# A change to a kernel

A Trainium2 kernel in raw Bass. Each change is traced through the code before it is run; then its result is given, and at the end why.

## The inputs

From the reference program:

~~~python
D_MODEL = 1024
BATCH = 1
SEQ = 256
DEPTH = 2
CHUNK = 64
D_MIX = D_MODEL
D_SSM = D_MIX // 2
SSM_GROUP_DIM = 16
SSM_GROUPS = D_SSM // SSM_GROUP_DIM
SSM_STATE = 64
D_ATTN = D_MIX - D_SSM
HEAD_DIM = 64
N_HEADS = D_ATTN // HEAD_DIM
N_KV_HEADS = 2
GQA_GROUP = N_HEADS // N_KV_HEADS
WINDOW = 128
WINDOW_CHUNKS = WINDOW // CHUNK
D_IN = D_SSM + D_ATTN + 2 * N_KV_HEADS * HEAD_DIM
D_FF = 2816
N_EXPERTS = 8
TOP_K = 2
D_FF_EXPERT = 3584
MOE_BLOCK = 128
N_DENSE = (DEPTH + 1) // 2
N_MOE = DEPTH // 2
RMS_EPS = 1e-6
NEG_INF = -1e30
kernel_name = "hybrid_s5_swa_sink_moe_adaln_trunk"
~~~

The reference program's inputs, by name, type and shape:

~~~text
x: float32 [1, 256, 1024]
c: float32 [1, 1024]
norm_mix_g: float32 [2, 1024]
norm_ffn_g: float32 [2, 1024]
w_ada: float32 [2, 1024, 6144]
b_ada: float32 [2, 6144]
w_in: float32 [2, 1024, 1280]
ssm_lam_re: float32 [2, 32, 64]
ssm_lam_im: float32 [2, 32, 64]
ssm_b_re: float32 [2, 32, 64, 16]
ssm_b_im: float32 [2, 32, 64, 16]
ssm_c_re: float32 [2, 32, 16, 64]
ssm_c_im: float32 [2, 32, 16, 64]
ssm_d: float32 [2, 512]
ssm_log_step: float32 [2, 32]
ssm_w_glu: float32 [2, 512, 512]
attn_sinks: float32 [2, 8]
out_norm_ssm_g: float32 [2, 512]
out_norm_attn_g: float32 [2, 512]
w_out: float32 [2, 1024, 1024]
ffn_w_gate: float32 [1, 1024, 2816]
ffn_w_up: float32 [1, 1024, 2816]
ffn_w_down: float32 [1, 2816, 1024]
moe_w_router: float32 [1, 1024, 8]
moe_w_gate: float32 [1, 8, 1024, 3584]
moe_w_up: float32 [1, 8, 1024, 3584]
moe_w_down: float32 [1, 8, 3584, 1024]
final_norm_g: float32 [1024]
~~~

## The kernel

This version passes the check below. Parts that the changes do not touch are left out, as marked.

~~~python
import math
from contextlib import ExitStack
import concourse.bass as bass
from concourse import mybir
F32 = mybir.dt.float32
F32R = mybir.dt.float32r
I32 = mybir.dt.int32
ALU = mybir.AluOpType
ACT = mybir.ActivationFunctionType
AX = mybir.AxisListType.X
P = 128
D = 1024
KC = D // P
T = 256
TT = T // P
DEPTH = 2
# ... lines 17 to 21 left out
HPK = HEADS // KVH
# ... lines 23 to 25 left out
FT = D_FF // P
E, F_E = 8, 3584
FE_T = F_E // P
FG = F_E // 512
CAP = P
JOBS = E * (T // CAP)
# ... lines 32 to 37 left out
SLOTS = 7
UNIT = 1024
SPLITS = 4
# ... lines 41 to 48 left out
N_PRM = _at
# ... lines 50 to 54 left out
N_CST = _at
SH_M, SC_M, G_M, SH_F, SC_F, G_F = range(6)
def build(nc, x, small, prm, bc, cst, w_ada, b_ada, w_in, w_glu, w_out, w_gate, w_up, w_down,
          moe_gate, moe_up, moe_down, final_g, out):
    with ExitStack() as ctx:
        sem = lambda name: ctx.enter_context(nc.semaphore(name))
        at = [(nc.sbuf_base + 63) // 64 * 64]
        def place(name, shape, dt=F32, offset=None):
            size = 4
            for n in shape[1:]:
                size *= n
            if offset is None:
                offset = at[0]
                at[0] += (size + 63) // 64 * 64
            return nc.alloc_sbuf_tensor_at(name, shape, dt, offset=offset)
# ... lines 70 to 73 left out
        ring = place("ring", [P, SLOTS, 2048])
# ... lines 75 to 77 left out
        xs = place("xs", [P, TT, D])
        xn = place("xn", [P, TT, D])
        r_hT = region(8192)
        hT = place("hT", [P, KC, T], offset=r_hT)
        gate_m = place("gate_m", [P, D])
        gate_f = place("gate_f", [P, D])
        k_st = place("k_st", [P, N_CST])
        prms = place("prms", [P, DEPTH, N_PRM])
# ... lines 86 to 89 left out
        gate_f1 = place("gate_f1", [P, D], offset=r_wide)
# ... lines 91 to 129 left out
        hT_hi = place("hT_hi", [P, KC, T], F32R, offset=r_blk + FT * T * 4)
        hT_lo = place("hT_lo", [P, KC, T], F32R, offset=r_hT)
        sil = place("sil", [P, 2 * T], offset=r_blk + FT * T * 4 + 8192)
        w_hi = [place(f"w_hi{i}", [P, UNIT], F32R, offset=r_split + 8192 * i) for i in range(SPLITS)]
        w_lo = [place(f"w_lo{i}", [P, UNIT], F32R, offset=r_split + 8192 * i + 4096) for i in range(SPLITS)]
# ... lines 135 to 141 left out
        e_sil = place("e_sil", [P, 512], offset=r_tab + 59392)
        sel = place("sel", [P, TT, CAP], offset=r_tab + 61440)
        selT = place("selT", [P, TT, P], offset=r_tab + 62464)
        r_acc = region(8192)
# ... lines 146 to 152 stand in the diff
        idx = place("idx", [P, TT, 8], mybir.dt.uint32)
        idx_f = place("idx_f", [P, TT, 8])
        g1 = place("g1", [P, TT])
        g2 = place("g2", [P, TT])
        oh1 = place("oh1", [P, TT, E])
        oh2 = place("oh2", [P, TT, E])
        chosen = place("chosen", [P, TT, JOBS + 1])
        rank = place("rank", [P, TT, JOBS + 1])
        gate_of = place("gate_of", [P, TT, JOBS + 1])
# ... lines 162 to 164 left out
        ps = ctx.enter_context(nc.psum_tensor("ps", [P, 8, 512], F32))
# ... lines 166 to 170 left out
        def const(name):
            a, b = CST[name]
            return k_st[:, a:b]
# ... lines 174 to 181 left out
        loaded = [sem(f"slot{i}_loaded") for i in range(SLOTS)]
        c_in, small_in, x_in, bc_in, gbias_in, fg_in, stored = (
            sem(n) for n in ("c_in", "small_in", "x_in", "bc_in", "gbias_in", "fg_in", "stored"))
        c_silu, c_spread = sem("c_silu"), sem("c_spread")
        mod_psum, mod_taken, mod_summed, mod_mix, mod_ffn = (
            sem(n) for n in ("mod_psum", "mod_taken", "mod_summed", "mod_mix", "mod_ffn"))
        x_updated, squares, variance, deviation, normed = (
            sem(n) for n in ("x_updated", "squares", "variance", "deviation", "normed"))
        turned, hT_dve, hT_act = sem("turned"), sem("hT_dve"), sem("hT_act")
        projected, proj_out = sem("projected"), sem("proj_out")
        sv_step, sv_angle, sv_trig, sv_ready = (sem(n) for n in ("sv_step", "sv_angle", "sv_trig", "sv_ready"))
        table0, table0_sin, table0_cos, table1 = (sem(n) for n in ("table0", "table0_sin", "table0_cos", "table1"))
        matrices, bu_psum, bu_used, scanned, rotated = (
            sem(n) for n in ("matrices", "bu_psum", "bu_used", "scanned", "rotated"))
        y_psum, y_skip, y_gelu = sem("y_psum"), sem("y_skip"), sem("y_gelu")
        glu_psum, glu_sig, ssm_sq, attn_sq, ss_psum = (
            sem(n) for n in ("glu_psum", "glu_sig", "ssm_sq", "attn_sq", "ss_psum"))
        kz_zero = sem("kz_zero")
        scores, shifted, exps, probs, probs_T, pT_act, pv_psum = (
            sem(n) for n in ("scores", "shifted", "exps", "probs", "probs_T", "pT_act", "pv_psum"))
        head_var, head_dev, head_ready = sem("head_var"), sem("head_dev"), sem("head_ready")
        out_psum, hT_high, hT_split, gu_silu, gu_out, down_psum = (
            sem(n) for n in ("out_psum", "hT_high", "hT_split", "gu_silu", "gu_out", "down_psum"))
        logits, diff, diff_e, picked, rank_psum, routed = (
            sem(n) for n in ("logits", "diff", "diff_e", "picked", "rank_psum", "routed"))
        e_high, e_low, e_free = sem("e_high"), sem("e_low"), sem("e_free")
        e_silu, e_prod, e_turned, eT_high, eT_ready = (
# ... lines 209 to 215 stand in the diff
            done = [0]
            def link(ins):
                done[0] += 1
                ins.then_inc(s, 1)
                eng.wait_ge(s, done[0])
# ... lines 221 to 224 left out
        ON_DVE = [(0, cg) for cg in range(5, 12)] + [(1, cg) for cg in range(12)]
        MODS = [(0, cg) for cg in range(12)] + [(1, cg) for cg in range(12)]
        def of_dve(l, cg):
            return KC - 2 if l == 0 and cg < 10 else KC
        def stream_mod(l, cg):
            for half in range(2):
                if (l, cg) in ON_DVE and (half == 0 or of_dve(l, cg) == KC):
                    used = (mod_summed, ON_DVE.index((l, cg)) + 1)
                else:
                    used = (mod_psum, MODS.index((l, cg)) + 1)
                stream.append((cols(w_ada[l], 4 * half, 4, 512 * cg, 512), (4, 512), used))
# ... lines 236 to 245 left out
        at_mod, at_in, at_glu, at_out, at_gu, at_down = {}, {}, {}, {}, {}, {}
        for l in range(DEPTH):
# ... lines 248 to 263 left out
            if l == 0:
                for g in range(GG):
                    at_gu[g] = len(stream)
                    for i, w in enumerate((w_gate, w_up)):
                        stream.append((cols(w[0], 0, KC, 256 * g, 256), (KC, 256), (e_low, 4 * g + 2 * i + 2)))
                    if g < GU_MODS:
                        stream_mod(*FFN_MODS[g])
                for n in range(GG):
                    at_down[n] = len(stream)
                    stream.append((cols(w_down[0], 2 * n, 2, 0, D), (2, D), (down_psum, n + 1 + n // (GG - 1))))
                    if n in DOWN_MODS:
                        stream_mod(*FFN_MODS[GU_MODS + DOWN_MODS.index(n)])
        U0 = 4 * GG
        base = len(stream)
        def slot(n, shape):
            return ring[:, n % SLOTS, :].rearrange("p (a b) -> p a b", a=shape[0])
        def chunk(eng, n):
            eng.wait_ge(loaded[n % SLOTS], 16 * (n // SLOTS + 1))
            return slot(n, stream[n][1])
        assert PER_JOB % SLOTS == 0 and UPJ % SPLITS == 0 and U0 % SPLITS == 0 and len(FFN_MODS) == GU_MODS + len(DOWN_MODS)
        turns = PER_JOB // SLOTS
        def loaded_by(job, k):
            return 16 * ((base + k) // SLOTS + 1) + 16 * turns * job
        block = ctx.enter_context(nc.Block())
# ... lines 288 to 295 stand in the diff
                    s, v = stream[n - SLOTS][2]
                    sp.wait_ge(s, v)
                sp.dma_start(slot(n, shape), src).then_inc(loaded[n % SLOTS], 16)
            for n in range(base):
                load(n)
                if n == 3:
                    sp.dma_start(xs[:], x[0].rearrange("(t p) d -> p t d", p=P)).then_inc(x_in, 16)
            def load_job(job, expert, first=False):
                def expert_cols(w, k0, kn, c0, cn):
                    return w[bass.ds(expert, 1)].rearrange("a (k p) n -> p (a k) n", p=P)[:, k0:k0 + kn, c0:c0 + cn]
                for k in range(PER_JOB):
                    if k < 4 * FG:
                        w = (moe_gate, moe_up)[k // 2 % 2][0]
                        src, shape = expert_cols(w, 4 * (k % 2), 4, 512 * (k // 4), 512), (4, 512)
                    else:
                        src, shape = expert_cols(moe_down[0], 2 * (k - 4 * FG), 2, 0, D), (2, D)
                    if first and k < SLOTS:
                        sp.wait_ge(*stream[base + k - SLOTS][2])
                    else:
                        sp.wait_ge(e_low, U0 + UPJ * job + 2 * (k - SLOTS + 1))
                    sp.dma_start(slot(base + k, shape), src).then_inc(loaded[(base + k) % SLOTS], 16)
# ... lines 317 to 319 left out
            sp.wait_ge(routed, 1)
# ... lines 321 to 326 left out
            for t in range(TT):
                sp.wait_ge(normed, 2 * 4 + t + 1)
                sp.dma_start(out[0, P * t:P * t + P, :], xn[:, t, :]).then_inc(stored, 16)
            sp.wait_ge(stored, 16 * TT)
# ... lines 331 to 354 left out
        def _(pool):
# ... lines 356 to 360 left out
            def load_gate(dst, src, s):
                pool.dma_start(dst[:], src.partition_broadcast(P)).then_inc(s, 16)
            def make_matrices(l):
                pool.wait_ge(bc_in, 16 * (l + 1))
                pool.wait_ge(small_in, 32)
# ... lines 366 to 391 left out
            def turn_back(l, j):
# ... lines 393 to 408 left out
                nc.gpsimd.tensor_tensor(im, im, st_t[j % 2][:], ALU.add).then_inc(rotated, 1)
# ... lines 410 to 420 left out
            pool.wait_ge(x_updated, 2)
# ... lines 422 to 424 left out
            pool.wait_ge(out_psum, 5)
            pool.wait_ge(mod_psum, 9)
# ... lines 427 to 435 left out
            pool.wait_ge(x_updated, 6)
            load_gate(gate_m, final_g, fg_in)
        @block.scalar
        def _(act):
            link = chain(act, act_step)
            A = nc.scalar.activation
            def norm(n):
                for t in range(TT):
                    act.wait_ge(x_updated, 2 * (n - 1) + t + 1) if n else act.wait_ge(x_in, 16)
                    if n == 2:
                        act.wait_ge(table1, 1)
                    A(xn[:, t, :], xs[:, t, :], ACT.Square, accum_out=sq_sum[:, t:t + 1]).then_inc(squares, 1)
                    act.wait_ge(variance, 2 * n + t + 1)
                    A(rstd[:, t:t + 1], rstd[:, t:t + 1], ACT.Sqrt).then_inc(deviation, 1)
            def modulate(n):
                which = n % 2
                act.wait_ge((mod_mix, mod_ffn)[which], n // 2 + 1)
                act.wait_ge(turned, 4 * (n + 1))
# ... lines 454 to 459 stand in the diff
            a, b = PRM["log_step"]
            A(sv["step"][:], prms[:, :, a:b], ACT.Exp).then_inc(sv_step, 1)
            act.wait_ge(sv_angle, 1)
# ... lines 463 to 466 left out
            for l in range(DEPTH):
# ... lines 468 to 473 left out
                for n, (kind, which) in enumerate(UNITS):
                    act.wait_ge(projected, 12 * l + n + 1)
                    if kind == "u":
                        nc.scalar.copy(uT[:, which, :], ps[:, 7, 0:T]).then_inc(proj_out, 1)
                    elif kind == "q":
                        nc.scalar.mul(qT[:, which, :], ps[:, 7, 0:T], HD ** -0.5).then_inc(proj_out, 1)
                    elif kind == "k":
                        act.wait_ge(kz_zero, l + 1)
                        link(nc.scalar.copy(kz[0:HD, 0, :], ps[0:HD, 7, 0:T]))
                        nc.scalar.copy(kz[HD:P, 1, :], ps[HD:P, 7, 0:T]).then_inc(proj_out, 1)
                    else:
                        nc.scalar.copy(vt[:, which, :], ps[:, 7, 0:P]).then_inc(proj_out, 1)
# ... lines 486 to 499 left out
                for t in range(TT):
                    act.wait_ge(probs_T, 2 * l + t + 1)
                    nc.scalar.copy(pT[:, t, :, :].rearrange("p h n -> p (h n)"),
                                   ps[:, 2 + 2 * t:4 + 2 * t, :].rearrange("p b n -> p (b n)")).then_inc(pT_act, 1)
# ... lines 504 to 528 stand in the diff
            act.wait_ge(diff, 1)
            A(g2[:], g2[:], ACT.Exp).then_inc(diff_e, 1)
            act.wait_ge(routed, 1)
            more = act.value_load(over[0:1, 0:1], min_val=0, max_val=1)
            def gathered_high(job):
                for h in range(2):
                    act.wait_ge(hg_mod, 2 * job + h + 1)
# ... lines 536 to 547 stand in the diff
                    for u in (2 * k, 2 * k + 1):
                        act.wait_ge(e_free, U0 + UPJ * job + u + 1)
# ... lines 550 to 555 stand in the diff
                        nc.scalar.copy(selT[:].rearrange("p t n -> p (t n)"), ps[:, 4, 0:T]).then_inc(selT_ready, 1)
                    g = (k - 5) // 4
                    if (k - 5) % 4 == 0 and 0 <= g < FG:
                        act.wait_ge(e_free, U0 + UPJ * job + SPLITS + 2 * (4 * g + 4))
                        act.wait_ge(e_prod, FG * job + g)
                        A(e_sil[:], ps[:, g % 2, :], ACT.Silu).then_inc(e_silu, 1)
                    g = (k - 10) // 4
                    if (k - 10) % 4 == 0 and 0 <= g < FG:
                        act.wait_ge(e_turned, FG * job + g + 1)
                        nc.scalar.copy(eT_hi[:, 4 * g:4 * g + 4, :].rearrange("p f n -> p (f n)"),
# ... lines 566 to 572 stand in the diff
                    act_job(job)
                products_out(JOBS)
            with act.Else():
                products_out(E)
            norm(4)
        @block.vector
        def _(dve):
            link = chain(dve, dve_step)
            V = nc.vector
            TTo, TS, STT = V.tensor_tensor, V.tensor_scalar, V.scalar_tensor_tensor
            def norm_tile(n, t):
                one = slice(t, t + 1)
                dve.wait_ge(squares, 2 * n + t + 1)
                TS(rstd[:, one], sq_sum[:, one], 1.0 / D, EPS, ALU.mult, ALU.add).then_inc(variance, 1)
                dve.wait_ge(deviation, 2 * n + t + 1)
                link(V.reciprocal(rstd[:, one], rstd[:, one]))
                if n < 4:
                    TS(xn[:, t, :], xs[:, t, :], rstd[:, one], None, ALU.mult).then_inc(normed, 1)
                else:
                    dve.wait_ge(fg_in, 16)
                    STT(xn[:, t, :], xs[:, t, :], rstd[:, one], gate_m[:], ALU.mult, ALU.mult).then_inc(normed, 1)
# ... lines 594 to 596 left out
            def take(l, cg):
                m = MODS.index((l, cg))
                dve.wait_ge(mod_psum, m + 1)
                bank = ps[:, mod_bank(m), :]
                if cg // 2 in (G_M, G_F):
                    dve.wait_ge(gbias_in, 32 if l == 0 else 64)
                    dst = (gate_m if cg // 2 == G_M else (gate_f, gate_f1)[l])[:, 512 * (cg % 2):512 * (cg % 2) + 512]
                    ins = TTo(dst, dst, bank, ALU.add)
                else:
                    if m:
                        dve.wait_ge(mod_taken, m)
                    if (l, cg) in ON_DVE:
                        ins = V.tensor_copy(mod_raw[:, 4 * cg:4 * cg + 4], bank[:, 0:4])
                    for i in () if (l, cg) in ON_DVE else range(4):
                        ins = V.tensor_tensor_reduce(mod_diag[:, i, :], bank[:, P * i:P * i + P], ident, 1.0, 0.0,
                                                     ALU.mult, ALU.add, mod_raw[:, 4 * cg + i:4 * cg + i + 1])
# ... lines 613 to 624 stand in the diff
                    else:
                        STT(part, w, c_act[:, k:k + 1], part, ALU.mult, ALU.add).then_inc(mod_summed, 1)
            def finish_mod(l, which):
                dve.wait_ge(mod_taken, 12 * l + (4 if which == 0 else 10))
# ... lines 629 to 631 left out
                link(TTo(mod_s[:, which, :], raw[:, shift, :], b[:, shift, :], ALU.add))
                link(STT(mod_a[:, which, :], raw[:, scale, :], 1.0, b[:, scale, :], ALU.add, ALU.add))
# ... lines 634 to 636 left out
            def modulate(n):
                which = n % 2
                dve.wait_ge(turned, 4 * n + 2)
                for kc in range(4):
                    TS(hT[:, kc, :], ps[:, 2 + kc // 2, 256 * (kc % 2):256 * (kc % 2) + 256],
                       mod_a[:, which, kc:kc + 1], mod_s[:, which, kc:kc + 1], ALU.mult, ALU.add).then_inc(hT_dve, 1)
            def state_scalars():
                a, b = PRM["lam_re"]
                lre = prms[:, :, a:b]
# ... lines 646 to 681 left out
            V.tensor_copy(c_wide[:], c_act[:].unsqueeze(2).to_broadcast([P, KC, P])).then_inc(c_spread, 1)
            dve.wait_ge(small_in, 32)
# ... lines 684 to 687 left out
            for l in range(DEPTH):
                if l == 0:
                    take(0, 0)
                    first_columns(V, 0, link, range(6, 7), tab_t[0]).then_inc(table0, 1)
# ... lines 692 to 695 left out
                if l == 0:
                    dve.wait_ge(table0, 1)
                    double(V, 0, 7, "cos", link, tab_t[0]).then_inc(table0_cos, 1)
# ... lines 699 to 702 left out
                def skip(u):
                    dve.wait_ge(y_psum, 8 * l + 2 * u + 2)
                    d0 = PRM["d_skip"][0] + u
                    STT(yT[:, u, :], uT[:, u, :], prms[:, l, d0:d0 + 1], ps[:, Y_BANK[u % 2], 0:T],
                        ALU.mult, ALU.add).then_inc(y_skip, 1)
                for j in range(8):
# ... lines 709 to 717 left out
                    link(TTo(zr, zr, rot_a[:], ALU.add))
# ... lines 719 to 721 left out
                    link(TTo(zi, zi, rot_b[:], ALU.subtract))
                    for q in range(2):
                        decay = sv["dec"][:, l, 2 * j + q:2 * j + q + 1].to_broadcast([P, T])
                        for v in (zr, zi):
                            ins = V.tensor_tensor_scan(v[:, q, :], decay, v[:, q, :], 0.0, ALU.mult, ALU.add)
                    if l:
                        link(ins)
                        ins = TTo(st_t[j % 2][:], zi, cs, ALU.mult)
                    ins.then_inc(scanned, 1)
# ... lines 731 to 738 stand in the diff
                if l == 0:
                    take(0, 8)
                    take(0, 9)
# ... lines 742 to 744 left out
                V.tensor_reduce(s_max[HD:P, 0, :], banks(HD, P, 2), AX, ALU.max)
                V.tensor_reduce(s_max[0:HD, 0, :], banks(0, HD, 2)[:, :, 0:CH], AX, ALU.max)
                link(V.tensor_reduce(s_max[:, 1, :], banks(0, P, 4), AX, ALU.max))
                sinks = par(l, "sinks").unsqueeze(1).to_broadcast([P, TT, HEADS])
                link(TTo(s_max[:], s_max[:], sinks, ALU.max))
                link(TTo(sinks_e[:], sinks, s_max[:], ALU.subtract))
                skip(3)
                for t in range(TT):
                    dve.wait_ge(rotated, 8 * l + 7 + t)
                    if t == 0:
                        V.memset(sc[0:HD, 0, :, CH:P], NEG)
                    for p0, p1, kn in ((0, HD, CH), (HD, P, P)) if t == 0 else ((0, P, P),):
                        ins = TTo(sc[p0:p1, t, :, 0:kn], banks(p0, p1, 2 + 2 * t)[:, :, 0:kn],
                                  s_max[p0:p1, t, :].unsqueeze(2).to_broadcast([p1 - p0, HEADS, kn]), ALU.subtract)
# ... lines 759 to 777 left out
                for b in range(2):
                    src = ps[:, 6 + b, :].rearrange("p (c j n) -> p j c n", c=2, j=HPK)
# ... lines 780 to 785 left out
                for u in range(UT):
                    g0 = PRM["g_attn"][0] + u
                    ins = TS(yT[:, UT + u, :], yT[:, UT + u, :], prms[:, l, g0:g0 + 1], None, ALU.mult)
                ins.then_inc(attn_sq, 1)
                dve.wait_ge(ss_psum, 2 * (l + 1))
                TS(head_ss[:, 0:2], ps[:, 4, 0:2], 1.0 / D_SSM, EPS, ALU.mult, ALU.add)
                TS(head_ss[:, 2:4], ps[:, 5, 0:2], 1.0 / D_SSM, EPS, ALU.mult, ALU.add).then_inc(head_var, 1)
                dve.wait_ge(head_dev, l + 1)
                V.reciprocal(head_rs[:], head_rs[:]).then_inc(head_ready, 1)
                dve.wait_ge(head_ready, l + 1)
                def join(t, n, bank, rs):
                    part = slice(512 * n, 512 * n + 512)
                    link(STT(resid[:, n, :], ps[:, bank, :], head_rs[:, rs:rs + 1], gate_m[:, part],
                             ALU.mult, ALU.mult))
                    return TTo(xs[:, t, part], xs[:, t, part], resid[:, n, :], ALU.add)
                for n in range(2):
                    for t in range(TT):
                        dve.wait_ge(out_psum, 5 * l + (1, 1, 2, 3)[2 * n + t])
                        link(join(t, n, 2 * n + t, t))
                for t in range(TT):
                    dve.wait_ge(out_psum, 5 * l + 4 + t)
# ... lines 807 to 825 stand in the diff
                                take(*FFN_MODS[g - 2])
                        if g:
                            product(g - 1)
                    product(GG - 1)
                    for i in range(GU_MODS, len(FFN_MODS)):
                        sum_mod(*FFN_MODS[i], range(KC))
                        if i > GU_MODS:
                            take(*FFN_MODS[i - 1])
                    take(*FFN_MODS[-1])
                    finish_mod(1, 0)
                    finish_mod(1, 1)
                    for t in range(TT):
                        dve.wait_ge(down_psum, GG + t)
                        for n in range(2):
                            bank = (6, 7, 0, 1)[2 * t + n]
                            part = slice(512 * n, 512 * n + 512)
                            link(TTo(resid[:, n, :], ps[:, bank, :], gate_f[:, part], ALU.mult))
                            ins = TTo(xs[:, t, part], xs[:, t, part], resid[:, n, :], ALU.add)
                            if n == 0:
                                link(ins)
                        ins.then_inc(x_updated, 1)
# ... lines 847 to 855 left out
            TTo(g2[:], top[:, :, 1], top[:, :, 0], ALU.subtract).then_inc(diff, 1)
# ... lines 857 to 863 left out
            TTo(chosen[:, :, 2 * E:], oh1[:, :, 0:1], oh2[:, :, 0:1], ALU.add).then_inc(picked, 1)
# ... lines 865 to 874 left out
            V.tensor_copy(rank[:, :, 0:E], r)
            TS(rank[:, :, E:2 * E], r, -float(CAP), None, ALU.add)
            V.tensor_copy(rank[:, :, 2 * E:], r[:, :, 0:1])
            link(V.tensor_reduce(over_f[:], ps[:, 7, 16:16 + E], AX, ALU.max))
# ... lines 879 to 885 left out
            def gathered_mod(job):
                for kc in range(KC):
                    if kc % 4 == 0:
                        dve.wait_ge(gathered, 2 * job + kc // 4 + 1)
                    TS(hg[:, kc, :], ps[:, 2 * (kc // 4), P * (kc % 4):P * (kc % 4) + P],
                       mod_a[:, 1, kc:kc + 1], mod_s[:, 1, kc:kc + 1], ALU.mult, ALU.add).then_inc(
                           hg_mod if kc % 4 == 3 else dve_job, 1)
            def gathered_low(job):
                for h in range(2):
                    dve.wait_ge(hg_high, 2 * job + h + 1)
# ... lines 896 to 921 stand in the diff
                    if (k - 5) % 4 == 0 and 0 <= g < FG:
                        dve.wait_ge(e_silu, FG * job + g + 1)
                        TTo(e_act[:, 512 * g:512 * g + 512], e_sil[:], ps[:, 2 + g % 2, :], ALU.mult).then_inc(e_prod, 1)
                    g = (k - 10) // 4
                    if (k - 10) % 4 == 0 and 0 <= g < FG:
                        dve.wait_ge(eT_high, FG * job + g + 1)
                        hi = eT_hi[:, 4 * g:4 * g + 4, :].rearrange("p f n -> p (f n)").bitcast(F32)
                        TTo(eT_lo[:, 4 * g:4 * g + 4, :].rearrange("p f n -> p (f n)"), ps[:, 4 + g % 2, :], hi,
                            ALU.subtract).then_inc(eT_ready, 1)
                    if k == 31:
                        dve.wait_ge(sel_turned, job + 1)
                        choose(job + 1)
                    if k == 37:
# ... lines 935 to 953 stand in the diff
            M = nc.tensor.matmul
            def mod_wide(l, cg):
                m = MODS.index((l, cg))
                if m >= 4:
                    pe.wait_ge(mod_taken, m)
                for half in range(2):
                    w = chunk(pe, at_mod[l, cg] + half)
                    for k in range(4):
                        ins = M(ps[:, mod_bank(m), :], c_wide[:, 4 * half + k, :], w[:, k, :],
                                start=(half == 0 and k == 0), stop=(half == 1 and k == 3))
                ins.then_inc(mod_psum, 1)
            def mod_ones(l, cg):
# ... lines 966 to 972 stand in the diff
                    ins = M(ps[:, mod_bank(m), :], ones, part, start=True, stop=not rest)
                    for k, w in rest:
                        ins = M(ps[:, mod_bank(m), :], c_wide[:, k, :], w, start=False, stop=(k == KC - 1))
                else:
                    for i in range(4):
                        c = slice(P * i, P * i + P)
                        ins = M(ps[:, mod_bank(m), i:i + 1], part[:, c], ones[:, 0:1], start=True, stop=not rest)
# ... lines 980 to 982 left out
                ins.then_inc(mod_psum, 1)
# ... lines 984 to 992 left out
            def wait_channels(n, kc):
                pe.wait_ge(hT_dve if kc < 4 else hT_act, 4 * n + kc % 4 + 1)
# ... lines 995 to 997 left out
            pe.wait_ge(small_in, 32)
            for l in range(DEPTH):
# ... lines 1000 to 1015 left out
                def drive(j):
                    pe.wait_ge(proj_out, 12 * l + UNITS.index(("u", j // 2)) + 1)
# ... lines 1018 to 1025 left out
                def read_out(j):
# ... lines 1027 to 1029 left out
                    for q in range(2):
                        for mat, st in ((c_re, st_re[j % 2]), (c_im, st_im[j % 2])):
                            first = j % 2 == 0 and q == 0 and mat is c_re
# ... lines 1033 to 1035 left out
                def score():
                    pe.wait_ge(proj_out, 12 * l + UNITS.index(("k", 0)) + 1)
# ... lines 1038 to 1110 left out
                project_out(0, 1, 1).then_inc(out_psum, 1)
                project_out(1, 0, 2).then_inc(out_psum, 1)
                pe.wait_ge(attn_sq, 2 * l + 1)
                sum_squares(5)
                project_out(1, 1, 3).then_inc(out_psum, 1)
                pe.wait_ge(attn_sq, 2 * (l + 1))
                for t in range(TT):
                    if t == 0:
# ... lines 1119 to 1133 stand in the diff
                                for f in range(2):
                                    o = ps[:, 2 + 2 * (g % 2) + i // 2, T * f:T * f + T]
                                    part = slice(P * f, P * f + P)
                                    M(o, hi[:, kk, part], hT_hi[:, kc, :], start=(kc == 0 and f == 0), stop=False,
                                      skip_group_check=True)
                                    M(o, hi[:, kk, part], hT_lo[:, kc, :], start=False, stop=False,
                                      skip_group_check=True)
                                    ins = M(o, lo[:, kk, part], hT_hi[:, kc, :], start=False, stop=(kc == KC - 1),
                                            skip_group_check=True)
                            ins.then_inc(e_free, 1)
# ... lines 1144 to 1147 left out
                    for n in range(FT // 2):
                        w = chunk(pe, at_down[n])
# ... lines 1150 to 1157 left out
                        if n - 2 in DOWN_MODS:
                            mod_ones(*FFN_MODS[GU_MODS + DOWN_MODS.index(n - 2)])
            for t in range(TT):
                for i, kc in enumerate(AS_READY):
                    if t == 0:
                        wait_channels(3, kc)
                    ins = M(ps[:, 6, E * t:E * t + E], hT[:, kc, P * t:P * t + P], w_router[:, kc, :],
# ... lines 1165 to 1167 left out
            M(ps[:, 7, 0:E], const("before"), chosen[:, 0, 0:E], start=True, stop=True)
            M(ps[:, 7, E:2 * E], const("before"), chosen[:, 1, 0:E], start=True, stop=False)
            M(ps[:, 7, E:2 * E], ones, chosen[:, 0, 0:E], start=False, stop=True)
            M(ps[:, 7, 2 * E:3 * E], ones, chosen[:, 0, 0:E], start=True, stop=False)
            M(ps[:, 7, 2 * E:3 * E], ones, chosen[:, 1, 0:E], start=False, stop=True).then_inc(rank_psum, 1)
            pe.wait_ge(routed, 1)
            more = pe.value_load(over[0:1, 0:1], min_val=0, max_val=1)
            def gather(job):
                pe.wait_ge(sel_made, TT * (job + 1))
                for kc in range(KC):
                    for t in range(TT):
                        ins = M(ps[:, 2 * (kc // 4), P * (kc % 4):P * (kc % 4) + P], xn[:, t, P * kc:P * kc + P],
# ... lines 1180 to 1192 stand in the diff
                    if k < 2:
                        pe.wait_ge(hg_ready, 2 * job + k + 1)
                    if k < 4 * FG:
                        g, which, half = k // 4, k // 2 % 2, k % 2
                        bank = ps[:, 2 * which + g % 2, :]
                        if half == 0 and which == 0 and g == 1:
                            pe.wait_ge(added, 4 * (job + 1))
                        if half == 0 and which == 0 and g >= 2:
                            pe.wait_ge(e_prod, FG * job + g - 1)
                        for i in range(2):
                            u = 2 * k + i
                            hi, lo = w_hi[u % SPLITS], w_lo[u % SPLITS]
                            pe.wait_ge(e_low, U0 + UPJ * job + u + 1)
                            for kc in range(2):
                                kk = 4 * half + 2 * i + kc
                                part = slice(512 * kc, 512 * kc + 512)
                                M(bank, hg_hi[:, kk, :], hi[:, part], start=(kk == 0), stop=False)
                                M(bank, hg_lo[:, kk, :], hi[:, part], start=False, stop=False)
                                ins = M(bank, hg_hi[:, kk, :], lo[:, part], start=False, stop=(kk == KC - 1))
                            ins.then_inc(e_free, 1)
                    else:
                        for i in range(2):
                            u = 2 * k + i
                            hi, lo = w_hi[u % SPLITS], w_lo[u % SPLITS]
                            pe.wait_ge(e_low, U0 + UPJ * job + u + 1)
# ... lines 1218 to 1220 left out
                            for h in range(2):
                                part = slice(512 * h, 512 * h + 512)
# ... lines 1223 to 1226 left out
                            ins.then_inc(e_free, 1)
                    if k == 1:
                        scatter(job)
                    if k == 3:
                        pe.wait_ge(sel_made, TT * (job + 1))
                        pe.wait_ge(added, 4 * job + 1)
# ... lines 1233 to 1248 left out
                        gather(job + 1)
            with pe.Fori(0, E) as job:
                pe_one(job)
# ... lines 1252 to 1260 stand in the diff
           ffn_w_down, moe_w_router, moe_w_gate, moe_w_up, moe_w_down, final_norm_g):
    import numpy as np
    import concourse.bacc as bacc
# ... lines 1264 to 1273 left out
    prm = np.concatenate([
# ... lines 1275 to 1287 left out
    cst = np.concatenate([
# ... lines 1289 to 1304 left out
~~~

## The check

Each version is built for the chip and then run in the instruction-level simulator with its race detector on. The run must end, and the outputs must be finite and agree with the reference within bounds. A version can fail by a data race, a semaphore race, a deadlock, NaN or inf, wrong values, a read of memory that it has not written, or a refusal by the build. The simulator fills memory that was never written with NaN and refuses most reads of bytes that still belong to an earlier tile.

## Change 1, to the kernel above

~~~diff
--- before.py
+++ after.py
@@ -146,7 +146,7 @@
         st_re = [place(f"st_re{i}", [P, 2, T], offset=(r_split + 24576, r_split + 30720)[i]) for i in range(2)]
         st_im = [place(f"st_im{i}", [P, 2, T], offset=(r_split + 26624, r_acc + 6144)[i]) for i in range(2)]
         acc = place("acc", [P, TT, D], offset=r_acc)
-        mod_acc = place("mod_acc", [P, 2, 512], offset=r_acc)
+        mod_acc = place("mod_acc", [P, 3, 512], offset=r_acc)
         mod_diag = place("mod_diag", [P, 4, P], offset=r_acc + 4096)
         lg = place("lg", [P, TT, E])
         top = place("top", [P, TT, 8])
@@ -209,7 +209,8 @@
             sem(n) for n in ("e_silu", "e_prod", "e_turned", "eT_high", "eT_ready"))
         sel_made, sel_turned, selT_ready, gathered, hg_mod, hg_high, hg_ready = (
             sem(n) for n in ("sel_made", "sel_turned", "selT_ready", "gathered", "hg_mod", "hg_high", "hg_ready"))
-        zeroed, y_out, scattered, added = sem("zeroed"), sem("y_out"), sem("scattered"), sem("added")
+        zeroed, y_out, scattered, last_scattered, added = (
+            sem(n) for n in ("zeroed", "y_out", "scattered", "last_scattered", "added"))
         dve_step, dve_job, act_step, pool_step = (
             sem(n) for n in ("dve_step", "dve_job", "act_step", "pool_step"))
         def chain(eng, s):
@@ -288,8 +289,6 @@
         @block.sync
         def _(sp):
             sp.dma_start(smalls[:], small).then_inc(c_in, 16)
-            sp.dma_start(prms[:], prm).then_inc(small_in, 16)
-            sp.dma_start(k_st[:], cst).then_inc(small_in, 16)
             def load(n):
                 src, shape, _ = stream[n]
                 if n >= SLOTS:
@@ -454,6 +453,8 @@
                 for kc in range(4, KC):
                     A(hT[:, kc, :], ps[:, 2 + kc // 2, 256 * (kc % 2):256 * (kc % 2) + 256], ACT.Identity,
                       bias=mod_s[:, which, kc:kc + 1], scale=mod_a[:, which, kc:kc + 1]).then_inc(hT_act, 1)
+            act.dma_start(prms[:], prm).then_inc(small_in, 16)
+            act.dma_start(k_st[:], cst).then_inc(small_in, 16)
             act.wait_ge(c_in, 16)
             A(c_act[:], c_col, ACT.Silu).then_inc(c_silu, 1)
             act.wait_ge(small_in, 32)
@@ -504,25 +505,28 @@
                 act.wait_ge(head_var, l + 1)
                 A(head_rs[:], head_ss[:], ACT.Sqrt).then_inc(head_dev, 1)
                 norm(2 * l + 1)
+                if l == 0:
+                    def high(g, i):
+                        src = chunk(act, at_gu[g] + i // 2)
+                        act.wait_ge(e_free, 4 * g + i + 1)
+                        nc.scalar.copy(w_hi[i][:], src[:, 4 * (i % 2):4 * (i % 2) + 4, :]).then_inc(e_high, 1)
+                    high(0, 0)
+                    high(0, 1)
                 modulate(2 * l + 1)
                 if l == 0:
-                    act.wait_ge(hT_dve, 8)
-                    act.wait_ge(hT_act, 8)
-                    link(nc.scalar.copy(hT_hi[:, 4:, :], hT[:, 4:, :]))
-                    nc.scalar.copy(hT_hi[:, 0:4, :], hT[:, 0:4, :]).then_inc(hT_high, 1)
+                    for half, done in ((0, hT_dve), (1, hT_act)):
+                        act.wait_ge(done, 8)
+                        nc.scalar.copy(hT_hi[:, 4 * half:4 * half + 4, :],
+                                       hT[:, 4 * half:4 * half + 4, :]).then_inc(hT_high, 1)
                     def silu(g):
                         act.wait_ge(e_free, SPLITS + 4 * (g + 1))
                         if g:
                             act.wait_ge(gu_out, g)
                         A(sil[:], ps[:, 2 + 2 * (g % 2), :], ACT.Silu).then_inc(gu_silu, 1)
-                    act.wait_ge(e_free, SPLITS)
                     for g in range(GG):
                         for i in range(4):
-                            u = 4 * g + i
-                            src = chunk(act, at_gu[g] + i // 2)
-                            if u >= SPLITS:
-                                act.wait_ge(e_free, u + 1)
-                            nc.scalar.copy(w_hi[i][:], src[:, 4 * (i % 2):4 * (i % 2) + 4, :]).then_inc(e_high, 1)
+                            if g or i >= 2:
+                                high(g, i)
                         if g:
                             silu(g - 1)
                     silu(GG - 1)
@@ -536,12 +540,10 @@
                     nc.scalar.copy(hg_hi[:, 4 * h:4 * h + 4, :], hg[:, 4 * h:4 * h + 4, :]).then_inc(hg_high, 1)
             def products_out(job):
                 act.wait_ge(e_free, U0 + UPJ * job + SPLITS)
-                act.wait_ge(scattered, job)
+                act.wait_ge(scattered, 2 * job)
                 for h in range(2):
                     nc.scalar.copy(y_sb[:, 512 * h:512 * h + 512], ps[:, 6 + h, :]).then_inc(y_out, 1)
-            gathered_high(0)
-            act.wait_ge(zeroed, 1)
-            def act_job(job):
+            def act_job(job, first=False):
                 for k in range(PER_JOB):
                     n = base + k
                     act.wait_ge(loaded[n % SLOTS], loaded_by(job, k))
@@ -550,6 +552,9 @@
                         nc.scalar.copy(w_hi[u % SPLITS][:],
                                        ring[:, n % SLOTS, UNIT * (u % 2):UNIT * (u % 2) + UNIT]).then_inc(e_high, 1)
                     if k == 1:
+                        if first:
+                            gathered_high(0)
+                            act.wait_ge(zeroed, 1)
                         products_out(job)
                     if k == 6:
                         act.wait_ge(sel_turned, job + 1)
@@ -566,7 +571,8 @@
                                        ps[:, 4 + g % 2, :]).then_inc(eT_high, 1)
                     if k == 38:
                         gathered_high(job + 1)
-            with act.Fori(0, E) as job:
+            act_job(0, first=True)
+            with act.Fori(1, E) as job:
                 act_job(job)
             with act.If(more > 0):
                 with act.Fori(E, JOBS) as job:
@@ -613,12 +619,12 @@
                 ins.then_inc(mod_taken, 1)
             def sum_mod(l, cg, ks):
                 d = ON_DVE.index((l, cg))
-                part = mod_acc[:, d % 2, :]
+                part = mod_acc[:, d % 3, :]
                 for k in ks:
                     w = chunk(dve, at_mod[l, cg] + k // 4)[:, k % 4, :]
                     if k == 0:
-                        if d >= 2:
-                            dve.wait_ge(mod_psum, MODS.index(ON_DVE[d - 2]) + 1)
+                        if d >= 3:
+                            dve.wait_ge(mod_psum, MODS.index(ON_DVE[d - 3]) + 1)
                         link(TS(part, w, c_act[:, 0:1], None, ALU.mult))
                     elif k < of_dve(l, cg) - 1:
                         link(STT(part, w, c_act[:, k:k + 1], part, ALU.mult, ALU.add))
@@ -731,8 +737,8 @@
                     if j in (3, 5, 7):
                         skip((j - 3) // 2)
                     if l == 0:
-                        if j in (2, 4, 5, 7):
-                            take(0, {2: 4, 4: 5, 5: 6, 7: 7}[j])
+                        if j in (3, 5, 6, 7):
+                            take(0, {3: 4, 5: 5, 6: 6, 7: 7}[j])
                         if j in (0, 2, 4, 5, 6):
                             cg = (5, 0, 6, 0, 7, 8, 9)[j]
                             sum_mod(0, cg, range(of_dve(0, cg)))
@@ -807,19 +813,28 @@
                     link(join(t, 0, 4 + 2 * t, 2 + t))
                     join(t, 1, 5 + 2 * t, 2 + t).then_inc(x_updated, 1)
                     norm_tile(2 * l + 1, t)
+                if l == 0:
+                    def low(g, i):
+                        dve.wait_ge(e_high, 4 * g + i + 1)
+                        part = ring[:, (at_gu[g] + i // 2) % SLOTS, UNIT * (i % 2):UNIT * (i % 2) + UNIT]
+                        TTo(w_lo[i][:], part, w_hi[i][:].bitcast(F32), ALU.subtract).then_inc(e_low, 1)
+                    low(0, 0)
                 modulate(2 * l + 1)
                 if l == 0:
-                    dve.wait_ge(hT_high, 1)
-                    TTo(hT_lo[:], hT[:], hT_hi[:].bitcast(F32), ALU.subtract).then_inc(hT_split, 1)
+                    low(0, 1)
+                    for half in range(2):
+                        dve.wait_ge(hT_high, half + 1)
+                        part = slice(4 * half, 4 * half + 4)
+                        TTo(hT_lo[:, part, :], hT[:, part, :], hT_hi[:, part, :].bitcast(F32),
+                            ALU.subtract).then_inc(hT_split, 1)
                     def product(g):
                         dve.wait_ge(gu_silu, g + 1)
                         TTo(a_T[:, 2 * g:2 * g + 2, :].rearrange("p f n -> p (f n)"), sil[:],
                             ps[:, 3 + 2 * (g % 2), :], ALU.mult).then_inc(gu_out, 1)
                     for g in range(GG):
                         for i in range(4):
-                            dve.wait_ge(e_high, 4 * g + i + 1)
-                            part = ring[:, (at_gu[g] + i // 2) % SLOTS, UNIT * (i % 2):UNIT * (i % 2) + UNIT]
-                            TTo(w_lo[i][:], part, w_hi[i][:].bitcast(F32), ALU.subtract).then_inc(e_low, 1)
+                            if g or i >= 2:
+                                low(g, i)
                             if 1 <= g <= GU_MODS:
                                 sum_mod(*FFN_MODS[g - 1], (2 * i, 2 * i + 1))
                             if i == 2 and 2 <= g <= GU_MODS + 1:
@@ -896,26 +911,28 @@
                     TTo(hg_lo[:, 4 * h:4 * h + 4, :], hg[:, 4 * h:4 * h + 4, :],
                         hg_hi[:, 4 * h:4 * h + 4, :].bitcast(F32), ALU.subtract).then_inc(hg_ready, 1)
             def add_products(job):
-                dve.wait_ge(scattered, job + 1)
                 dve.wait_ge(added, 4 * job)
                 for t in range(TT):
+                    dve.wait_ge(scattered, 2 * job + t + 1)
                     for h in range(2):
                         part = slice(512 * h, 512 * h + 512)
                         STT(acc[:, t, part], ps[:, (4, 5, 1, 3)[2 * t + h], :], gate_of[:, t, bass.ds(job, 1)],
                             acc[:, t, part], ALU.mult, ALU.add).then_inc(added, 1)
             choose(0)
-            link(V.memset(selT[:], 0.0))
-            link(V.memset(ps[:, 6:8, :], 0.0))
-            V.memset(acc[:], 0.0).then_inc(zeroed, 1)
-            gathered_mod(0)
-            gathered_low(0)
-            def dve_one(job):
+            def dve_one(job, first=False):
                 for k in range(PER_JOB):
                     n = base + k
                     for u in (2 * k, 2 * k + 1):
                         dve.wait_ge(e_high, U0 + UPJ * job + u + 1)
                         TTo(w_lo[u % SPLITS][:], ring[:, n % SLOTS, UNIT * (u % 2):UNIT * (u % 2) + UNIT],
                             w_hi[u % SPLITS][:].bitcast(F32), ALU.subtract).then_inc(e_low, 1)
+                    if k == 0 and first:
+                        gathered_mod(0)
+                        gathered_low(0)
+                        link(V.memset(selT[:], 0.0))
+                        link(V.memset(ps[:, 6:8, :], 0.0))
+                        V.memset(acc[:], 0.0).then_inc(zeroed, 1)
+                        dve.wait_ge(zeroed, 1)
                     if k == 3:
                         add_products(job)
                     g = (k - 5) // 4
@@ -935,19 +952,26 @@
                         gathered_mod(job + 1)
                     if k == 39:
                         gathered_low(job + 1)
-            with dve.Fori(0, E) as job:
+            dve_one(0, first=True)
+            with dve.Fori(1, E) as job:
                 dve_one(job)
             with dve.If(more > 0):
                 with dve.Fori(E, JOBS) as job:
                     dve_one(job)
-                add_products(JOBS)
-                dve.wait_ge(added, 4 * (JOBS + 1))
+                dve.wait_ge(added, 4 * JOBS)
             with dve.Else():
-                add_products(E)
-                dve.wait_ge(added, 4 * (E + 1))
+                dve.wait_ge(added, 4 * E)
             for t in range(TT):
                 link(TTo(acc[:, t, :], acc[:, t, :], gate_f1[:], ALU.mult))
-                TTo(xs[:, t, :], xs[:, t, :], acc[:, t, :], ALU.add).then_inc(x_updated, 1)
+                link(TTo(xs[:, t, :], xs[:, t, :], acc[:, t, :], ALU.add))
+            for t in range(TT):
+                dve.wait_ge(last_scattered, t + 1)
+                for h in range(2):
+                    part = slice(512 * h, 512 * h + 512)
+                    link(STT(acc[:, t, part], ps[:, (4, 5, 1, 3)[2 * t + h], :], gate_of[:, t, E:E + 1],
+                             gate_f1[:, part], ALU.mult, ALU.mult))
+                    ins = TTo(xs[:, t, part], xs[:, t, part], acc[:, t, part], ALU.add)
+                ins.then_inc(x_updated, 1)
             norm(4)
         @block.tensor
         def _(pe):
@@ -966,7 +990,7 @@
                 m, d = MODS.index((l, cg)), ON_DVE.index((l, cg))
                 pe.wait_ge(mod_taken, m if m <= 10 else m - 1)
                 pe.wait_ge(mod_summed, d + 1)
-                part = mod_acc[:, d % 2, :]
+                part = mod_acc[:, d % 3, :]
                 k0 = of_dve(l, cg)
                 rest = [(k, chunk(pe, at_mod[l, cg] + 1)[:, k - 4, :]) for k in range(k0, KC)]
                 if cg // 2 in (G_M, G_F):
@@ -1119,15 +1143,19 @@
                         pe.wait_ge(head_var, l + 1)
                     project_out(2, t, 4 + 2 * t)
                     project_out(3, t, 5 + 2 * t).then_inc(out_psum, 1)
+                if l == 0:
+                    pe.wait_ge(out_psum, 5)
+                    pe.sem_inc(e_free, 2)
                 turn(2 * l + 1)
                 if l == 0:
-                    pe.wait_ge(hT_split, 1)
-                    pe.sem_inc(e_free, SPLITS)
+                    pe.sem_inc(e_free, SPLITS - 2)
                     for g in range(GG):
                         if g >= 2:
                             pe.wait_ge(gu_out, g - 1)
                         for i in range(4):
                             pe.wait_ge(e_low, 4 * g + i + 1)
+                            if g == 0 and i < 2:
+                                pe.wait_ge(hT_split, i + 1)
                             hi, lo = (v[i][:].rearrange("p (k n) -> p k n", k=4) for v in (w_hi, w_lo))
                             for kk in range(4):
                                 kc = 4 * (i % 2) + kk
@@ -1180,13 +1208,13 @@
                                 sel[:, t, :], start=(t == 0), stop=(t == TT - 1))
                     if kc % 4 == 3:
                         ins.then_inc(gathered, 1)
-            def scatter(job):
+            def scatter(job, done=scattered):
                 pe.wait_ge(y_out, 2 * (job + 1))
                 for t in range(TT):
                     for h in range(2):
                         ins = M(ps[:, (4, 5, 1, 3)[2 * t + h], :], selT[:, t, :], y_sb[:, 512 * h:512 * h + 512],
                                 start=True, stop=True)
-                ins.then_inc(scattered, 1)
+                    ins.then_inc(done, 1)
             gather(0)
             def pe_one(job):
                 for k in range(PER_JOB):
@@ -1252,9 +1280,9 @@
             with pe.If(more > 0):
                 with pe.Fori(E, JOBS) as job:
                     pe_one(job)
-                scatter(JOBS)
+                scatter(JOBS, last_scattered)
             with pe.Else():
-                scatter(E)
+                scatter(E, last_scattered)
 def kernel(x, c, norm_mix_g, norm_ffn_g, w_ada, b_ada, w_in, ssm_lam_re, ssm_lam_im,
            ssm_b_re, ssm_b_im, ssm_c_re, ssm_c_im, ssm_d, ssm_log_step, ssm_w_glu,
            attn_sinks, out_norm_ssm_g, out_norm_attn_g, w_out, ffn_w_gate, ffn_w_up,
~~~

### Trace

1. Hunks in order.
   - `mod_acc` grows to [P,3,512].
   - New semaphore `last_scattered`.
   - The `prms` and `k_st` DMAs move from SP to ACT.
   - ACT: `high(0,0)` and `high(0,1)` precede `modulate(1)`; `hT_high` counts halves; `products_out` waits `scattered` at 2*job; job 0 is peeled.
   - DVE: `sum_mod` uses slot d % 3; `take` moves to j = 3, 5, 6, 7; `low` is split out; `hT_split` counts halves; `add_products` waits per t; job 0 is peeled and the last products are added separately.
   - PE: slot d % 3; `e_free` is seeded as 2+2; `hT_split` waits move into g = 0; `scatter` increments per t.

2. Does the third slot of `mod_acc` hit another tile? Three slots take 6144 bytes. Slot 2 is r_acc+4096..6144, exactly `mod_diag` (4*128*4 = 2048 bytes). `st_im[1]` starts at r_acc+6144, so it is clear. `mod_diag` is written only for pairs outside `ON_DVE`, cg 0..4 of layer 0, the last being `take(0, 4)`, now at j=3. Slot 2 is first written at d=2, `sum_mod(0, 7)` at j=4. Both writers are DVE, and the linked z operations of j=4 wait in between. No `mod_diag` write follows, so the alias is harmless.

3. Slot reuse: d=3, (0,8) at j=5, waits for `mod_psum` of (0,5), value 6. d=4 waits for (0,6), value 7. d=18 waits on d=15. PE uses the same d % 3. Each wait names the last reader of its slot, so no overwrite is open.

4. Can the later takes starve PE? `mod_ones(0,5)` waits `mod_taken` 5, now given at j=3 instead of j=2; `mod_ones(0,6)` needs 6, given at j=5 instead of j=4; `mod_ones(0,7)` needs 7, given at j=6 instead of j=5. A stall results if PE places `mod_ones(0,5)` ahead of the drive that DVE needs for j=3, or similarly later. Those PE lines are left out. The printed lines show no cycle, and this stays a residual risk.

5. The moved DMAs: each adds 16 to `small_in`, and readers wait for 32, the full total. ACT issues them before its first wait, and HWDGE from ACT is legal for a plain copy. Closed by `act.wait_ge(small_in, 32)`.

6. FFN seed: PE waits `out_psum` 5, then adds 2. `high(0,0)` needs 1 and `high(0,1)` needs 2. ACT reaches them after `norm(1)`, hence after `x_updated` 2 and both `variance` increments. DVE runs `low(0,0)` after `norm_tile(1, 1)`, so ACT is not waiting on anything behind `low`. PE reaches the seed without either. The chunk is `at_gu[0]`, whose seven predecessors belong to mixing. No cycle appears. Other tenants of r_split+0..16384 are partly left out; mixing matmuls are finished by `out_psum` 5 and the DVE residual work by `x_updated` 2.

7. Second seed: +2 after `turn(1)`. ACT needs 3 and 4 for i=2, 3, after its `hT_dve` 8 wait and its own modulate. For g=1, i=0 the wait is 5 = 4 seeds plus unit 0 finished, the last reader of `w_hi[0]`. At g=10, i=3 it is 44, meaning unit 39 finished. The counts hold.

8. The halves of hT: half 0 is copied after `hT_dve` 8 and half 1 after `hT_act` 8. DVE subtracts in place (`hT_lo` is at `r_hT`) on the same half after `hT_high` 1 or 2. PE unit i=0 uses kc 0..3 after `hT_split` 1; i=1 uses kc 4..7 after 2; i=2, 3 follow both. PSUM: g=0 writes banks 2 and 3, which DVE's modulate has read by `hT_dve` 8. g=1 writes banks 4 and 5, which ACT has read by `hT_act` 8. Both are ordered.

9. Job 0, the circular-looking part. ACT k=0 copies units 0 and 1 (`e_free` already U0+4), k=1 copies units 2 and 3, and then `gathered_high(0)` waits `hg_mod`. DVE k=0 needs only `e_high` U0+2, then runs `gathered_mod(0)`, and `gathered_low(0)` waits `hg_high`, which ACT gives without needing `e_low` of k=1. DVE then clears and raises `zeroed`; ACT passes and copies banks 6 and 7 to `y_sb`. PE k=0 waits `hg_ready` 1, k=1 waits 2 and `e_low` U0+4, and `scatter(0)` waits `y_out` 2. The chain ends.

10. Is anything read before it is cleared? `selT` and banks 6 and 7 are memset before `zeroed`. ACT reads after it, and PE scatters after `y_out`, so it inherits that order. `acc` is cleared by DVE before `add_products(0)`, with `dve.wait_ge(zeroed, 1)` between. PE writes banks 0 and 2 only after DVE's gathered reads, through `hg_ready`. Banks 6 and 7 are written again only in the down phase.

11. Removed waits: ACT now writes `w_hi` alongside `choose(0)` and `gather(0)`. The printed SBUF operands there are `xn` and `sel`, neither placed at r_split. Placements of `hg` and `hg_hi` are left out.

12. Scatter counts: job j gives `scattered` 2j+1 and 2j+2. `add_products` waits the same, and `products_out(j)` waits 2j, all of job j-1. At j=7: 15, 16 and 14. Final `products_out(E)` waits 16, which eight scatters supply; with overflow 32 from sixteen. DVE reads banks 4 and 5 while PE writes 1 and 3, so the banks differ. PE's `added` waits stay at four per job.

13. The ending: `added` reaches 4*E or 4*JOBS, matching the new waits. `last_scattered` gives 1 and 2. Does column E of `gate_of` fit the overflow branch, which used column JOBS? The former `add_products(E)` applied column E to the product of expert E-1, so the columns lag one job. Job 15 also belongs to expert 7, so column 16 should carry the same expert gate; the fill lines are left out. The new STT has one PSUM input and SBUF `gate_f1`. `acc[t, part]` is free for overwrite, since the linked adds into `xs` are complete. `x_updated` still totals 8, which `norm(4)` needs as 7 and 8.

14. Weighing: no printed line forms a race or a false value. The riskiest new access is slot 2 over `mod_diag`, closed by `take(0, 4)` at j=3 before `sum_mod(0, 7)` at j=4. The unseen PE placement of `mod_ones` is the main residual, as a possible deadlock. The forecast is a pass.

Verdict before the run: it passes the check (chance of passing: 77 in 100).

### Result

The version passed the check.

## Why change 1 passed

A near version deadlocked:

~~~text
DeadlockException: Deadlock detected!
simulate(): machine quiescent with 15 timeline(s) still parked — deadlock:
  Core 0: DVE waits for an instruction of its own.
  The program has branches, so an instruction said to be still to come may never run.
  Core 0: DVE is stuck at I-5494 (TensorTensor, kernel.py:924): dve_step (Sem194) is 317 and must be >= 325. DVE I-5494 (TensorTensor, kernel.py:924) would add 1, but DVE is stuck at it; 8 more instructions would add to it.
  Core
~~~

From that version to this one:

~~~diff
--- before.py
+++ after.py
@@ -210,5 +210,6 @@
         sel_made, sel_turned, selT_ready, gathered, hg_mod, hg_high, hg_ready = (
             sem(n) for n in ("sel_made", "sel_turned", "selT_ready", "gathered", "hg_mod", "hg_high", "hg_ready"))
-        zeroed, y_out, scattered, added = sem("zeroed"), sem("y_out"), sem("scattered"), sem("added")
+        zeroed, y_out, scattered, last_scattered, added = (
+            sem(n) for n in ("zeroed", "y_out", "scattered", "last_scattered", "added"))
         dve_step, dve_job, act_step, pool_step = (
             sem(n) for n in ("dve_step", "dve_job", "act_step", "pool_step"))
@@ -918,17 +919,4 @@
                         STT(acc[:, t, part], ps[:, (4, 5, 1, 3)[2 * t + h], :], gate_of[:, t, bass.ds(job, 1)],
                             acc[:, t, part], ALU.mult, ALU.add).then_inc(added, 1)
-            def last_products(job):
-                dve.wait_ge(added, 4 * job)
-                for t in range(TT):
-                    link(TTo(acc[:, t, :], acc[:, t, :], gate_f1[:], ALU.mult))
-                    link(TTo(xs[:, t, :], xs[:, t, :], acc[:, t, :], ALU.add))
-                for t in range(TT):
-                    dve.wait_ge(scattered, 2 * job + t + 1)
-                    for h in range(2):
-                        part = slice(512 * h, 512 * h + 512)
-                        link(STT(acc[:, t, part], ps[:, (4, 5, 1, 3)[2 * t + h], :], gate_of[:, t, job:job + 1],
-                                 gate_f1[:, part], ALU.mult, ALU.mult))
-                        ins = TTo(xs[:, t, part], xs[:, t, part], acc[:, t, part], ALU.add)
-                    ins.then_inc(x_updated, 1)
             choose(0)
             def dve_one(job, first=False):
@@ -971,7 +959,18 @@
                 with dve.Fori(E, JOBS) as job:
                     dve_one(job)
-                last_products(JOBS)
+                dve.wait_ge(added, 4 * JOBS)
             with dve.Else():
-                last_products(E)
+                dve.wait_ge(added, 4 * E)
+            for t in range(TT):
+                link(TTo(acc[:, t, :], acc[:, t, :], gate_f1[:], ALU.mult))
+                link(TTo(xs[:, t, :], xs[:, t, :], acc[:, t, :], ALU.add))
+            for t in range(TT):
+                dve.wait_ge(last_scattered, t + 1)
+                for h in range(2):
+                    part = slice(512 * h, 512 * h + 512)
+                    link(STT(acc[:, t, part], ps[:, (4, 5, 1, 3)[2 * t + h], :], gate_of[:, t, E:E + 1],
+                             gate_f1[:, part], ALU.mult, ALU.mult))
+                    ins = TTo(xs[:, t, part], xs[:, t, part], acc[:, t, part], ALU.add)
+                ins.then_inc(x_updated, 1)
             norm(4)
         @block.tensor
@@ -1210,5 +1209,5 @@
                     if kc % 4 == 3:
                         ins.then_inc(gathered, 1)
-            def scatter(job):
+            def scatter(job, done=scattered):
                 pe.wait_ge(y_out, 2 * (job + 1))
                 for t in range(TT):
@@ -1216,5 +1215,5 @@
                         ins = M(ps[:, (4, 5, 1, 3)[2 * t + h], :], selT[:, t, :], y_sb[:, 512 * h:512 * h + 512],
                                 start=True, stop=True)
-                    ins.then_inc(scattered, 1)
+                    ins.then_inc(done, 1)
             gather(0)
             def pe_one(job):
@@ -1282,7 +1281,7 @@
                 with pe.Fori(E, JOBS) as job:
                     pe_one(job)
-                scatter(JOBS)
+                scatter(JOBS, last_scattered)
             with pe.Else():
-                scatter(E)
+                scatter(E, last_scattered)
 def kernel(x, c, norm_mix_g, norm_ffn_g, w_ada, b_ada, w_in, ssm_lam_re, ssm_lam_im,
            ssm_b_re, ssm_b_im, ssm_c_re, ssm_c_im, ssm_d, ssm_log_step, ssm_w_glu,
~~~

The easiest place to break was the final accumulation after the DVE branch. `link` counts in Python, `done[0] += 1`, so code emitted in both arms is counted twice while only one arm runs.

In the near version, `last_products` stood in both arms. Each call has eight links: four in the first loop and four in the second. The If arm's call, emitted first, raised the Python count by eight. On the Else path the first linked instruction brought `dve_step` to 317, while its wait asked for 317 + 8 = 325. I-5494, the next TensorTensor, never started. The message gives exactly these values, and DVE waits for itself. The rule comes from the code and is confirmed by the message.

This version emits the linked block once, after both arms. In place of the two calls, the arms hold `dve.wait_ge(added, 4 * JOBS)` and `dve.wait_ge(added, 4 * E)`, which leave `done` alone.

Constants in shared code must also be branch-independent. The last scatter would take `scattered` to 18 after E jobs or 34 after JOBS. `scatter(E, last_scattered)` and `scatter(JOBS, last_scattered)` instead give 1 and 2 on either path, matching `dve.wait_ge(last_scattered, t + 1)`. The column `gate_of[:, t, E:E + 1]` is fixed too; its fill lines are not printed.

On a chip. No chip run of this version is shown, and a pass in the simulator leaves that open.

The trace in hindsight. The forecast was right. Steps 12 and 13 decided the tail by matching `added`, `last_scattered` and `x_updated`, but no step checked `link`'s build-time count across the branches, the real risk.

Step 2 is false in "the last being `take(0, 4)`": cg 4 gives 4 // 2 = 2, `G_M`, so that take adds into `gate_m`. The last `mod_diag` writer is `take(0, 3)`, ordered before the first modulation by `finish_mod`'s wait for `mod_taken` 4. Step 14 repeats it in "closed by `take(0, 4)` at j=3".

Steps 4, 6, 11 and 13 rested partly on left-out lines. The pass settles step 4's deadlock doubt for the simulated run. The near version's gap of eight at its second linked instruction places its run in the Else arm. On the same inputs the passing run would take that arm too, so the pass does not test column E after the overflow jobs.

To carry over. When semaphore-counted code moves into or out of runtime branches, check whether a build-time counter such as `done[0]` advances for arms that do not run, and whether every wait after the join holds one value on both paths.
